# A change to a kernel

A Trainium2 kernel in raw Bass. Each change is traced through the code before it is run; then its result is given, and at the end why.

## The inputs

From the reference program:

~~~python
D_MODEL = 1024
BATCH = 1
SEQ = 256
DEPTH = 2
GRID_W = 64
N_BRANCH = 4
BRANCH_W = 256
HEAD_DIM = 64
ATT_HEADS = 4
ATT_KV_HEADS = 2
ATT_BLOCK = 128
ROPE_THETA = 10000.0
QK_EPS = 1e-6
RW_HEADS = 4
RW_DECAY_LORA = 64
RW_A_LORA = 64
RW_G_LORA = 128
RW_GN_EPS = 64e-5
RW_SIZES = (BRANCH_W, BRANCH_W, BRANCH_W, RW_DECAY_LORA, RW_DECAY_LORA, RW_A_LORA, RW_G_LORA)
RW_COLS = sum(RW_SIZES)
S5_GROUP = 16
S5_GROUPS = BRANCH_W // S5_GROUP
S5_STATE = 64
ML_HEADS = 4
ML_CHUNK = 64
ML_CONV_W = 5
IN_SIZES = (ATT_HEADS * HEAD_DIM, ATT_KV_HEADS * HEAD_DIM, ATT_KV_HEADS * HEAD_DIM, RW_COLS, BRANCH_W,
            2 * BRANCH_W, BRANCH_W, 2 * ML_HEADS, 2 * ML_HEADS, BRANCH_W)
IN_COLS = sum(IN_SIZES)
D_FF = 2816
N_EXPERTS = 8
TOP_K = 2
D_FF_EXPERT = 3584
N_DENSE = (DEPTH + 1) // 2
N_MOE = DEPTH // 2
ALPHA = (2 * DEPTH) ** 0.25
BETA = (8 * DEPTH) ** -0.25
LN_EPS = 1e-5
kernel_name = 'hybrid_gated_parallel_encoder'
~~~

The reference program's inputs, by name, type and shape:

~~~text
x: float32 [1, 256, 1024]
w_in: float32 [2, 1024, 2896]
b_in: float32 [2, 2896]
att_gq: float32 [2, 64]
att_gk: float32 [2, 64]
rw_mix: float32 [2, 2, 1088]
rw_w0: float32 [2, 2, 256]
rw_w2: float32 [2, 2, 64, 256]
rw_a0: float32 [2, 256]
rw_a2: float32 [2, 64, 256]
rw_g2: float32 [2, 128, 256]
rw_kk: float32 [2, 256]
rw_ka: float32 [2, 256]
rw_rk: float32 [2, 4, 64]
rw_ln_g: float32 [2, 256]
rw_ln_b: float32 [2, 256]
s5_lam_re: float32 [2, 2, 16, 64]
s5_lam_im: float32 [2, 2, 16, 64]
s5_log_dt: float32 [2, 2, 16]
s5_b_re: float32 [2, 16, 64, 16]
s5_b_im: float32 [2, 16, 64, 16]
s5_c_re: float32 [2, 2, 16, 16, 64]
s5_c_im: float32 [2, 2, 16, 16, 64]
s5_d: float32 [2, 256]
s5_glu_w: float32 [2, 256, 256]
s5_glu_b: float32 [2, 256]
ml_conv_w: float32 [2, 5, 512]
ml_conv_b: float32 [2, 512]
ml_ib: float32 [2, 2, 4]
ml_fb: float32 [2, 2, 4]
w_gate: float32 [2, 4, 1024, 1024]
b_gate: float32 [2, 4, 1024]
w_branch: float32 [2, 4, 256, 1024]
w_out: float32 [2, 1024, 1024]
ln1_g: float32 [2, 1024]
ln1_b: float32 [2, 1024]
ffn_w1: float32 [1, 1024, 2816]
ffn_w3: float32 [1, 1024, 2816]
ffn_w2: float32 [1, 2816, 1024]
moe_router: float32 [1, 1024, 8]
moe_w1: float32 [1, 8, 1024, 3584]
moe_w3: float32 [1, 8, 1024, 3584]
moe_w2: float32 [1, 8, 3584, 1024]
ln2_g: float32 [2, 1024]
ln2_b: float32 [2, 1024]
~~~

## The kernel

This version passes the check below. Parts that the changes do not touch are left out, as marked.

~~~python
from contextlib import ExitStack
import numpy as np
import concourse.bass as bass
from concourse import mybir
from concourse.alu_op_type import AluOpType as ALU
F32 = mybir.dt.float32
I32 = mybir.dt.int32
U32 = mybir.dt.uint32
ACT = mybir.ActivationFunctionType
AX = mybir.AxisListType.X
P = 128
T = 256
TT = T // P
D = 1024
KT = D // P
DEPTH = 2
# ... lines 17 to 25 left out
ALPHA = (2 * DEPTH) ** 0.25
# ... lines 27 to 31 left out
RING = 4
EX_RING = 7
UNIT = 3 * KT * P
PITCH = T + 4
NTILE = 23
(U0, Q0, K0, V0, R0, RK0, RV0, WD, GL, AIF, MQ0, MV0, MO0) = (0, 2, 4, 5, 6, 8, 10, 12, 13, 14, 15, 19, 21)
# ... lines 38 to 43 stand in the diff
BRANCHES = [br for br, k in MERGE_UNITS if k == 4]
EX_STEPS = DFE // P
STRIP = 64
# ... lines 47 to 49 left out
PV = {}
# ... lines 51 to 55 left out
PM = {}
for _name, _n in [("a2", W), ("g2", W), ("w2", W), ("bre", 2 * P), ("bim", 2 * P), ("cre", 512), ("cim", 512),
                  ("glu", 2 * W), ("router", KT * NE)]:
    PM[_name] = (sum(n for _, n in PM.values()), _n)
NPM = sum(n for _, n in PM.values())
CO = {}
# ... lines 62 to 68 stand in the diff
def constants():
    c = np.zeros((P, NCO), np.float32)
    def put(name, a):
        at, n = CO[name]
        c[:, at:at + n] = np.asarray(a, np.float32).reshape(P, n)
# ... lines 74 to 95 left out
    for d in range(2):
        for lev in range(6):
            s = 1 << lev
            pair = j // (2 * s) == i // (2 * s)
# ... lines 100 to 111 left out
    put("tie", np.broadcast_to([1e6] + [NE - 1 - e for e in range(1, NE)], (P, NE)))
    put("places", np.broadcast_to(np.concatenate([k * np.array(PLACES) for k in (1, 2, 3)]), (P, 3 * NE)))
    put("turn", np.broadcast_to(TURN, (P, NE)))
# ... lines 115 to 121 stand in the diff
    shape = list(a.shape)
    shape[axis] = n
    return a.to_broadcast(shape)
def encoder(nc, A):
    with ExitStack() as ctx:
# ... lines 127 to 130 left out
        banks = [ctx.enter_context(nc.psum_tensor(f"bank{i}", [P, 512], F32)) for i in range(8)]
        RB = 6
        ring = sb("ring", [P, RING, UNIT])
        x_tok = sb("x_tok", [P, TT, D])
        xT = sb("xT", [P, KT, T])
# ... lines 136 to 150 left out
        def area(at, *shape):
            n = int(np.prod(shape))
            assert at + n <= ARENA, (at, shape)
            v = arena[:, at:at + n]
            if len(shape) == 1:
                return v
            names = "abcde"[:len(shape)]
            return v.rearrange(f"p ({' '.join(names)}) -> p {' '.join(names)}", **dict(zip(names, shape)))
        def C(name, k=0, n=None):
            at, m = CO[name]
            return cst[:, at + k:at + (m if n is None else k + n)]
        def V(name, k=0, n=1):
            at, _ = PV[name]
            return pv[:, at + k:at + k + n]
        def M(name, k=0, n=None):
            at, m = PM[name]
# ... lines 167 to 169 left out
        S = {n: sem(n) for n in (
# ... lines 171 to 174 left out
            "rw_sq", "rw_ss", "rw_bonus", "rw_V", "rw_cum", "rw_exp", "rw_feat", "rw_tok", "rw_M", "rw_CT", "rw_P",
            "rw_X", "rw_XT", "rw_Z", "rw_U", "rw_Y", "rw_S", "rw_yc", "rw_ysq", "rw_rs", "rw_done",
            "s5_par", "s5_mag", "s5_c", "s5_bu", "s5_rn", "s5_fr", "s5_cos", "s5_sin", "s5_prod", "s5_read", "s5_poly", "s5_th", "s5_g",
# ... lines 178 to 184 stand in the diff
            "ys_ready", "yT_turned", "ys_lo", "ys_hi",
            "z_filled", "z_init", "z_added", "selw_turned", "y_part", "xs_staged", "xg_gathered",
            "xg_moved", "part_filled")}
        slot_loaded = [sem(f"slot{i}_loaded") for i in range(RING)]
        extra_loaded = [sem(f"extra{i}_loaded") for i in range(EX_RING - RING)]
        issued = {}
        def inc(ins, name):
            issued[name] = issued.get(name, 0) + 1
            return ins.then_inc(S[name], 1)
        def stepper(eng, own):
            def step(ins, name=None, hold=True):
                name = name or own
                inc(ins, name)
                if hold:
                    eng.wait_ge(S[name], issued[name])
            return step
        units = {}
        stream = []
        def slot(u):
            return ring[:, u % RING, :]
        def add_unit(key, src, shape):
            u = len(stream)
            n = int(np.prod(shape))
            names = "abc"[:len(shape)]
            dst = slot(u)[:, 0:n].rearrange(f"p ({' '.join(names)}) -> p {' '.join(names)}",
                                            **dict(zip(names, shape)))
            units[key] = u
            stream.append((key, src, dst))
        first_ff = {}
        for L in range(DEPTH):
            for k, (j, n) in enumerate(IN_UNITS):
                add_unit(("in", L, k), A["w_in"][L, j:j + n].rearrange("n p c -> p n c"), (n, D))
            for br, k in MERGE_UNITS:
# ... lines 218 to 220 left out
                else:
                    add_unit(("branch", L, br), A["w_branch"][L, br], (2, D))
            for k in range(4):
                add_unit(("out", L, k), A["w_out"][L, k], (2, D))
# ... lines 225 to 231 stand in the diff
            u = units[key]
            pe.wait_ge(slot_loaded[u % RING], 16 * slot_uses(u))
            return stream[u][2]
        jobs, job_at = [], {}
        unfilled, filled_at = [], {}
        unit_end = {}
        used_before = {}
# ... lines 239 to 295 left out
        def sums_done(L, br, k):
            return 16 * L + 4 * BRANCHES.index(br) + k + 1
        extra = [area(UNIT * k, UNIT) for k in range(EX_RING - RING)]
# ... lines 299 to 304 stand in the diff
        sel, selw, selwT = area(15396, TT, CAP), area(18640, TT, P), area(15780, T)
        ro = area(16036, 40, 16)
        logitsT = area(16800, T)
        CAPP = 96
        yT = area(17100, 2, KT, CAPP)
# ... lines 310 to 317 stand in the diff
            elif kt % 2 == 0 and tt:
                name, value = ("xT_ready", 4 * (call - 1) + 3) if kt < 4 else ("xT_ready_dve", 2 * (call - 1) + 1)
                eng.wait_ge(S[name], value + kt % 4 // 2)
# ... lines 321 to 328 stand in the diff
        HIDDEN_BANK, HIDDEN_LAST = (0, 1, 0, 1, 0, 1, 4), (3, 3, 2, 2, 2, 2, 7)
        ACTIVE_H = ff_h.rearrange("p a b -> p (a b)")[:, 0:EX_RING * CAP].rearrange("p (a b) -> p a b", a=EX_RING)
# ... lines 331 to 340 left out
        def _(pe):
            releases = {}
            def open_bank(name, release, count=None, bank=None):
                n = len(jobs)
                releases[release] = count or releases.get(release, 0) + 1
                if bank is None:
                    if n >= RB:
                        pe.wait_ge(S[jobs[n - RB][0]], jobs[n - RB][1])
# ... lines 349 to 360 left out
            def unit_ends(key, name):
                unit_end[units[key]] = (name, issued[name])
# ... lines 363 to 378 left out
            def project_first(tt, kts):
                w = unit_wait(pe, ("in", 1, 0))
                if tt == 0 and kts[0] == 0:
                    open_bank(("in", 1, 0), "p_ready", bank=6)
                for kt in kts:
                    wait_xT(pe, 2, tt, kt)
                    for j in range(2):
                        last = mm(banks[6][:, j * T + tt * P:j * T + (tt + 1) * P], w[:, j, kt * P:(kt + 1) * P],
                                  xT[:, kt, tt * P:(tt + 1) * P], start=(tt == kt == j == 0), stop=(kt == KT - 1),
                                  skip_group_check=True)
# ... lines 389 to 391 left out
            def hidden_first(tt, kts):
                u0 = first_ff[0]
                for i in range(2):
                    if tt == 0 and kts[0] == 0:
                        pe.wait_ge(slot_loaded[i], 16 * slot_uses(u0 + i))
                    for g in range(2):
                        for kt in kts:
                            if i == g == 0:
                                wait_xT(pe, 1, tt, kt)
                            last = mm(banks[6 + i][:, g * T + tt * P:g * T + (tt + 1) * P],
                                      ring[:, i, (g * KT + kt) * P:(g * KT + kt + 1) * P],
# ... lines 403 to 409 stand in the diff
                for kt in kts:
                    wait_xT(pe, 3, tt, kt)
                    for c in range(0, P, STRIP):
                        o = tt * P + c
                        last = mm(banks[6][c:c + STRIP, tt * NE:(tt + 1) * NE], xT[:, kt, o:o + STRIP],
                                  M("router", kt * NE, NE), start=(tt == kt == 0), stop=(kt == KT - 1),
# ... lines 416 to 427 stand in the diff
                for k, (j0, n) in list(enumerate(IN_UNITS))[L:]:
                    if j:
                        w = unit_wait(pe, ("in", L, k))
# ... lines 431 to 433 left out
                    for i in range(n):
                        if j == 1:
                            unit_wait(pe, ("in", L, k))
# ... lines 437 to 667 left out
            def s5_read(L, n):
                d, half = n // 2, n % 2
# ... lines 670 to 672 left out
                for k in range(4):
                    for i in range(4):
                        col = (0, 1, 2, 2)[k]
                        last = mm(banks[6 + half][32 * i:32 * i + 32, 0:T],
                                  s5_cc[:, col, (d * S5T + half * 4 + i) * 32:(d * S5T + half * 4 + i + 1) * 32],
                                  s5_pr[k][:, i, :], start=(d == 0 and k == 0), stop=(d == 1 and k == 3),
                                  skip_group_check=True)
# ... lines 680 to 760 left out
            def branch(L, br, quarters, halves=(0, 1), bank=None):
                w = unit_wait(pe, ("branch", L, br))
# ... lines 763 to 780 left out
            def out_projection(L):
                b = [banks[job_at["out", L, k]] for k in range(4)]
                for u in range(4):
                    w = unit_wait(pe, ("out", L, u))
                    pe.wait_ge(S["mg_done"], 4 * L + u + 1)
# ... lines 786 to 788 left out
                    for c, k in order:
                        kt = 2 * u + c
                        last = mm(b[k][:, :], merged[:, kt, (k // 2) * P:(k // 2 + 1) * P],
                                  w[:, c, (k % 2) * 512:(k % 2 + 1) * 512], start=False, stop=(kt == KT - 1),
                                  skip_group_check=True)
                        if kt == KT - 1:
                            fill(last)
                    if u < 3:
                        inc(last, "unit_used")
                    unit_ends(("out", L, u), "unit_used" if u < 3 else "bank_filled")
# ... lines 799 to 838 stand in the diff
                z_start(range(0, 2))
                pe.wait_ge(S["ro_done"], 1)
                b = open_bank(("rank",), "dve_freed", bank=7)
# ... lines 842 to 847 left out
            def z_start(parts):
                for k in parts:
                    residual(banks[2 + k], k // 2, k % 2, False).then_inc(S["z_filled"], 1)
            def experts():
# ... lines 852 to 869 left out
                def block(it, at, n):
                    loads = pe.snap(at * 16)
                    steps = pe.snap(at * EX_RING)
                    def hidden(s):
                        sem_, before = ex_loaded[s]
                        pe.wait_ge(sem_, loads + 16 * (before + 1))
                        pe.wait_ge(S["h_ready"], steps + (h0 + s - HIDDEN_LAST[s] + 1))
                        strips(ex_slot[s], xg, banks[HIDDEN_BANK[s]], n)
                    def down(s):
                        pe.wait_ge(S["h_ready"], steps + (h0 + s + 1))
                        for dt in range(KT):
                            for c in range(0, P, STRIP):
                                o = 2 * D + dt * P + c
                                last = mm(banks[2 + dt // 4][c:c + STRIP, dt % 4 * CAP:dt % 4 * CAP + n],
                                          ex_slot[s][:, o:o + STRIP], ACTIVE_H[:, s, 0:n],
                                          start=(s == 0 and dt % 4 == 0), stop=(s == EX_RING - 1),
                                          skip_group_check=True)
                        last.then_inc(S["unit_used"], 1)
# ... lines 888 to 949 left out
            def strips(w, rhs, bank, n):
                for g in range(2):
                    for kt in range(KT):
                        for c in range(0, P, STRIP):
                            at = (g * KT + kt) * P + c
# ... lines 955 to 985 left out
        def flat(a):
            return a.rearrange("p a b -> p (a b)")
        @block.scalar
        def _(act):
# ... lines 990 to 1048 left out
            def s5_tables(L, part):
                q = lambda k: s5_q[:, k, :]
                if part == 0:
                    act.wait_ge(S["s5_par"], 3 * L + 1)
                    step(f(q(1), V("ldt", 0, 16), ACT.Exp), "s5_mag")
                if part == 1:
                    act.wait_ge(S["s5_par"], 3 * L + 2)
                    step(f(q(5), q(2), ACT.Exp), "s5_mag")
                    act.wait_ge(S["s5_par"], 3 * L + 3)
                    step(f(q(9), q(8), ACT.Sin, scale=3.14159250), "s5_mag")
                    step(f(q(11), q(8), ACT.Abs), None)
                    step(f(q(10), q(11), ACT.Sin, scale=-3.14159250, bias=HALFPI), "s5_mag")
# ... lines 1061 to 1206 left out
            def norm(k, scale):
                f(small[:, 60:61], C("ones", 0, 1), ACT.Sqrt)
                for tt in range(TT):
                    if tt and k < 3:
                        read_xT(k + 1, ((0, 0, (0, 1)),))
                    act.wait_ge(S["ln_sum"], TT * k + tt + 1)
# ... lines 1213 to 1216 left out
            def gate_hidden(s, i, n, bank, first=False, before=0):
                act.wait_ge(S["h_filled"], before + (s + 1))
                if not first:
# ... lines 1220 to 1234 stand in the diff
                for k, kt in enumerate(kts):
                    f(xg[:, kt, :], banks[bank][:, k * CAP:(k + 1) * CAP], ACT.Identity, scale=ln_cols[:, 2, 0, kt:kt + 1],
                      bias=ln_cols[:, 2, 1, kt:kt + 1]).then_inc(S["xg_ready"], 1)
# ... lines 1238 to 1244 left out
                with act.Fori(0, passes) as ps:
                    for e in range(NE):
                        it = act.snap(ps * NE + e)
                        steps = act.snap(it * EX_STEPS)
                        at = act.snap(it * BLOCKS)
                        for s in range(EX_STEPS):
                            b = s // EX_RING
                            if s % EX_RING == 0:
                                if b or e:
                                    act.wait_ge(S["xg_gathered"], at + b)
# ... lines 1255 to 1259 left out
                nc.scalar.copy(ys[0:CAP, 0:512], banks[0][0:CAP, :]).then_inc(S["ys_lo"], 1)
            act.dma_start(pv[:, :], A["pv"][0]).then_inc(S["pv_loaded"], 16)
            act.dma_start(cst[:, 0:EARLY], A["cst"][:, 0:EARLY]).then_inc(S["early_loaded"], 16)
            act.wait_ge(S["x_hi_loaded"], 16)
            act.dma_start(pm[:, :], A["pm"][0]).then_inc(S["pm_loaded"], 16)
# ... lines 1265 to 1286 left out
        def _(dve):
# ... lines 1288 to 1330 left out
            def s5_tables(L, part):
# ... lines 1332 to 1569 left out
            def s5(L):
                q = lambda k: s5_q[:, k, :]
                s5_fraction(L, 0)
                for n in range(4):
                    cos, sin = s5_cos[n % 2], s5_sin[n % 2]
                    d, half = n // 2, n % 2
# ... lines 1576 to 1621 left out
            def mlstm(L):
# ... lines 1623 to 1636 left out
                def weights(h):
                    dve.wait_ge(S["ml_E"], 4 * L + h + 1)
                    dve.wait_ge(S["ml_S"], 4 * L + h + 1)
                    pair = lambda a: a.rearrange("p a b c -> p a (b c)")
# ... lines 1641 to 1677 left out
            def products(L, br, quarters):
                for k in quarters:
                    b = bank_of(dve, ("br", L, br, k))
                    dve.wait_ge(S["mg_gate"], gates_done(L, br, k))
                    dst = flat(merged[:, 2 * k:2 * k + 2, :])
                    t = mg_t if br else mg_t0
                    step(stt(dst if br == 2 else t, gate_chunk(br, k), 1.0, b[:, :], ALU.add, ALU.mult), "mg_sum")
# ... lines 1685 to 1701 stand in the diff
                            o = slice(hf * 512, (hf + 1) * 512)
                            step(stt(x_tok[:, tt, o], sums(tt, hf), ln_mv[:, tt, 0:1], ln_gb[:, 0, o], ALU.subtract,
                                     ALU.mult), hold=hf == 1)
                    dve.wait_ge(S["ln_sd"], TT * k + tt + 1)
                    step(nc.vector.reciprocal(ln_rstd[:, tt:tt + 1], ln_rstd[:, tt:tt + 1]))
                    for hf in range(2):
                        o = slice(hf * 512, (hf + 1) * 512)
                        if k == 3:
                            step(stt(x_tok[:, tt, o], x_tok[:, tt, o], ln_rstd[:, tt:tt + 1], ln_gb[:, 1, o], ALU.mult,
                                     ALU.add), "ln_done", hold=False)
# ... lines 1712 to 1735 stand in the diff
                b = bank_of(dve, ("logits",))
                step(cp(R(1), b[:, 0:16]), "dve_freed")
                for tt in range(TT):
# ... lines 1739 to 1769 left out
            counts, key, place = ro[:, 11, 0:NE], ro[:, 28, 0:NE], ro[:, 28, NE:2 * NE]
# ... lines 1771 to 1804 left out
            def experts():
# ... lines 1806 to 1817 left out
                def expert(it, e):
                    steps = dve.snap(it * EX_STEPS)
                    at = dve.snap(it * BLOCKS)
                    y = yT[:, e % 2, :, :]
                    for s in range(EX_STEPS):
                        b, i = s // EX_RING, s % EX_RING
                        bank = banks[HIDDEN_BANK[i]]
# ... lines 1825 to 1867 left out
                for n, (bank, kts) in enumerate(FIRST_GATHERS[0:2]):
                    dve.wait_ge(S["xg_filled"], n + 1)
                    for k, kt in enumerate(kts):
                        normed(xg, kt, banks[bank][:, k * CAP:(k + 1) * CAP]).then_inc(S["xg_ready"], 1)
                dve.wait_ge(S["xg_ready"], KT)
# ... lines 1873 to 1879 left out
                with dve.Fori(0, passes) as ps:
                    for e in range(NE):
                        expert(dve.snap(ps * NE + e), e)
                    ts(rank9, rank9, PASS, None, ALU.subtract).then_inc(S["rank_moved"], 1)
# ... lines 1884 to 1887 left out
                cp(ys[0:CAP, 512:D], banks[1][0:CAP, :]).then_inc(S["ys_hi"], 1)
# ... lines 1889 to 1895 left out
            for L in range(DEPTH):
# ... lines 1897 to 1901 left out
                norm(2 * L, lambda tt, hf: bank_of(dve, ("out", L, 2 * tt + hf))[:, :], 0.5, "ln_z")
                if L == 0:
                    dve.wait_ge(S["ln_cols_loaded"], 16)
# ... lines 1905 to 1911 stand in the diff
                    router()
                    experts()
                    norm(3, final_sums, 1.0)
        @block.sync
        def _(sp):
            def load(u, end=None):
                _, src, dst = stream[u]
                if u >= RING:
                    name, value = unit_end[u - RING]
                    sp.wait_ge(S[name], value)
                sp.dma_start(dst, src).then_inc(slot_loaded[u % RING], 16)
            first = stream[0][2]
            sp.dma_start(xT[:, 0:4, :], A["xT"][:, 0:4, :]).then_inc(S["x_lo_loaded"], 16)
# ... lines 1925 to 1942 stand in the diff
                if s >= len(extra):
                    name, value = unit_end[first_ff[1] + s - len(extra) - RING]
                    sp.wait_ge(S[name], value)
                sp.dma_start(ex_slot[s], A["moe"][0, s]).then_inc(ex_loaded[s][0], 16)
            def expert_unit(steps, s, src):
                sp.wait_ge(S["unit_used"], steps + (used_before["experts"] + s - EX_RING + 1))
                sp.dma_start(ex_slot[s % EX_RING], src).then_inc(ex_loaded[s % EX_RING][0], 16)
            all_units = A["moe"].rearrange("e s p c -> (e s) p c")
            def one_pass(ps):
                for s in range(EX_RING, EX_STEPS):
                    expert_unit(ps * (NE * EX_STEPS), s, A["moe"][0, s])
                for e in range(1, NE):
                    unit = sp.value_load(ex_id[0:1, e:e + 1], min_val=0, max_val=NE - 1) * EX_STEPS
                    with sp.Fori(0, BLOCKS) as b:
                        steps = sp.snap((ps * NE + e) * EX_STEPS + b * EX_RING)
                        for i in range(EX_RING):
                            sp.wait_ge(S["unit_used"], steps + (used_before["experts"] + i - EX_RING + 1))
# ... lines 1960 to 1962 left out
            sp.wait_ge(S["passes_ready"], 1)
            sp.wait_ge(S["ids_ready"], 1)
# ... lines 1965 to 1971 left out
            for n in range(2 * TT):
                tt, o = n // 2, slice((n % 2) * 512, (n % 2 + 1) * 512)
                sp.wait_ge(S["ln_done"], n + 1)
                sp.dma_start(A["out"][tt * P:(tt + 1) * P, o], x_tok[:, tt, o]).then_inc(S["stored"], 16)
            sp.wait_ge(S["stored"], 16 * 2 * TT)
        @block.gpsimd
        def _(pool):
            nc.gpsimd.memset(proj[:, :, 0:2], 0.0)
            nc.gpsimd.memset(proj[:, :, 2 + T:PITCH], 0.0).then_inc(S["pads_zeroed"], 1)
            pool.dma_start(ln_cols[:, :, :, :], A["ln_cols"]).then_inc(S["ln_cols_loaded"], 16)
            pool.wait_ge(S["ml_done"], 1)
            pool.dma_start(pv[:, :], A["pv"][1]).then_inc(S["pv2_loaded"], 16)
            pool.dma_start(pm[:, :], A["pm"][1]).then_inc(S["pm2_loaded"], 16)
            pool.wait_ge(S["mg_done"], 4)
# ... lines 1986 to 1988 left out
            pool.dma_start(ln_gb[:, :, :], A["ln"].partition_broadcast(P)).then_inc(S["lnp_loaded"], 16)
# ... lines 1990 to 2008 left out
def tables(a):
    f = np.float32
    cols = in_columns()
    flat = cols.reshape(-1)
# ... lines 2013 to 2025 left out
    out["w_out"] = a["w_out"].reshape(DEPTH, 4, 2, P, D).transpose(0, 1, 3, 2, 4)
    def mlp(w1, w3, w2):
# ... lines 2028 to 2034 stand in the diff
                               for n in ("ln1", "ln2")]).transpose(3, 0, 1, 2)
    out["xT"] = a["x"][0].T.reshape(KT, P, T).transpose(1, 0, 2)
# ... lines 2037 to 2039 left out
    for L in range(DEPTH):
        def put(name, x, table=pv, at=PV):
            o, n = at[name]
            table[L, :, o:o + n] = x
# ... lines 2044 to 2056 left out
        for name, key in (("a0", "rw_a0"), ("kk", "rw_kk"), ("ka", "rw_ka"), ("rk", "rw_rk"), ("lng", "rw_ln_g"),
                          ("lnb", "rw_ln_b"), ("s5d", "s5_d"), ("glub", "s5_glu_b"), ("lre", "s5_lam_re"),
                          ("lim", "s5_lam_im"), ("convb", "ml_conv_b"), ("bgate", "b_gate")):
# ... lines 2060 to 2073 left out
        for name, key in (("bre", "s5_b_re"), ("bim", "s5_b_im")):
# ... lines 2075 to 2080 left out
        for name, key in (("cre", "s5_c_re"), ("cim", "s5_c_im")):
# ... lines 2082 to 2092 left out
def kernel(**inputs):
# ... lines 2094 to 2097 left out
    A, arrays = {}, {}
    for name, a in data.items():
        arrays[f"in_{name}"] = a
        A[name] = nc.dram_tensor(f"in_{name}", a.shape, mybir.dt.from_np(a.dtype), kind="ExternalInput").ap()
    A["out"] = nc.dram_tensor("out_x", (T, D), F32, kind="ExternalOutput").ap()
# ... lines 2103 to 2105 left out
~~~

## The check

Each version is built for the chip and then run in the instruction-level simulator with its race detector on. The run must end, and the outputs must be finite and agree with the reference within bounds. A version can fail by a data race, a semaphore race, a deadlock, NaN or inf, wrong values, a read of memory that it has not written, or a refusal by the build. The simulator fills memory that was never written with NaN and refuses most reads of bytes that still belong to an earlier tile.

## Change 1, to the kernel above

~~~diff
--- before.py
+++ after.py
@@ -38,6 +38,7 @@
 ROW_I, ROW_F = 64, 96
 IN_UNITS = [(0, 2)] + [(j, 3) for j in range(2, NTILE, 3)]
 FF_STEPS = DFF // P
+FF_PAIRS = FF_STEPS // 2
 MERGE_UNITS = [(2, 0), (2, 1), (2, 2), (2, 3), (2, 4), (0, 0), (0, 1), (0, 2), (0, 3), (1, 0), (1, 1), (1, 2), (1, 3),
                (0, 4), (3, 0), (1, 4), (3, 1), (3, 2), (3, 3), (3, 4)]
 GATES = [u for u in MERGE_UNITS if u[1] < 4]
@@ -62,7 +63,7 @@
 for _name, _n in [("trow", T), ("eps", 8), ("ones", P), ("ident", P), ("mean64", P), ("sum64", P), ("rot", P), ("cos", T), ("sin", T), ("cmask", 4 * CH),
                   ("lmask", 12 * CH), ("reset", T), ("win", 2 * 3 * P), ("before", P),
                   ("cap", CAP), ("eye64", CH), ("e8", NE), ("tie", NE), ("places", 3 * NE), ("skip", NE), ("turn", NE),
-                  ("resid", 2 * P)]:
+                  ("resid", 3 * P)]:
     CO[_name] = (sum(n for _, n in CO.values()), _n)
 NCO = sum(n for _, n in CO.values())
 EARLY = CO["ident"][0]
@@ -115,7 +116,7 @@
     put("skip", np.broadcast_to(PASS - np.array(PLACES), (P, NE)))
     put("e8", np.broadcast_to(np.arange(NE), (P, NE)))
     put("eps", np.broadcast_to([1e-6, 64e-5, 1e-5, np.pi / 2, 1.0, 4e-5, MAGIC, -MAGIC], (P, 8)))
-    put("resid", np.concatenate([ALPHA * np.eye(P), 2 * ALPHA * np.eye(P)], 1))
+    put("resid", np.concatenate([ALPHA * np.eye(P), 2 * ALPHA * np.eye(P), -ALPHA * np.eye(P)], 1))
     return c
 def bc(ap, axis, n):
     a = ap.unsqueeze(axis)
@@ -178,7 +179,8 @@
             "s5_glu", "s5_done",
             "ml_conv", "ml_tanh", "ml_qk", "ml_f", "ml_ln", "ml_rows", "ml_col", "ml_v", "ml_S", "ml_D", "ml_E",
             "ml_W", "ml_em", "ml_h", "ml_done", "ml_o", "ml_stored", "ml_G",
-            "mg_gate", "mg_sum", "mg_done", "ln_sum", "ln_sd", "ln_z", "ln_z2", "ln_done", "dn_half", "h_filled", "h_silu",
+            "x_sums", "up_sums", "up_freed", "gate_summed", "dn_sums", "dn_part",
+            "mg_gate", "mg_sum", "mg_done", "ln_sum", "ln_sd", "ln_z", "ln_z2", "ln_done", "h_filled", "h_silu",
             "h_ready", "y_lo", "y_hi",
             "ro_done", "ro_diff", "ro_exp", "sel_ready", "xg_filled", "xg_ready", "sc_filled",
             "wT_ready", "passes_ready", "ids_ready", "rank_moved",
@@ -225,7 +227,9 @@
             first_ff[L] = len(stream)
             if L == 0:
                 for s in range(FF_STEPS):
-                    add_unit(("ff", s), A["ffn"][s].unsqueeze(1), (1, UNIT))
+                    add_unit(("ff", s), A["ffn_up"][s].unsqueeze(1), (1, 2 * D))
+                for p in range(FF_PAIRS):
+                    add_unit(("down", p), A["ffn_down"][p], (2, D))
         def slot_uses(u):
             return u // RING + 1
         def unit_wait(pe, key):
@@ -299,6 +303,12 @@
         ln_gb = area(9216, 2, D)
         ln_bs, ln_mv, ln_rstd = area(11264, TT, 2, 6), area(11288, TT, 2), area(11292, TT)
         ff_sl, ff_h = area(11300, 2, T), area(11812, 4, T)
+        up_sum = [area(9216, 4, 512), area(12836, 4, 512)]
+        x_sum, h_all = area(7168, 4, 4, P), area(1536, FF_STEPS, T)
+        h_sum = area(0, 2, 4, P)
+        up_mix = area(14884, 7, P)
+        dn_sum = area(7168, 4, 512)
+        dn_mix = [area(9216, 512), area(12836, 512), area(13348, 512)]
         xg, xg_next = area(12836, KT, CAP), area(13604, KT, CAP)
         ys_part, x_cols = area(14372, 2 * P), area(14628, TT, 2 * P)
         ys = area(12836, D)
@@ -310,8 +320,8 @@
         z_sum = xT.rearrange("p k t -> p (k t)").rearrange("p (a d) -> p a d", a=TT)
         nine = [area(16676 + 20 * k, TT, NE + 2) for k in range(3)]
         rank9, choice9, weight9 = (a[:, :, 0:NE + 1] for a in nine)
-        def resid(doubled):
-            return C("resid", P * doubled, P)
+        def resid(kind):
+            return C("resid", P * kind, P)
         def wait_xT(eng, call, tt, kt):
             if kt % 4 == 0 and not tt:
                 eng.wait_ge(S["xT_ready"], 4 * (call - 1) + kt // 4 + 1)
@@ -321,8 +331,12 @@
         FILL_GATES = {0: (0, 3), 1: (1, 0), 2: (1, 1), 3: (1, 2), 4: (1, 3)}
         ROWS_LEVEL, TOKENS_LEVEL = 3, (1, 2)
         S5_BU_AT, S5_READ_AT, S5_ANGLE_AT = 1, {6: 0, 8: 1, 10: 2}, {1: 0, 3: 1, 5: 2, 7: 3}
-        S5_TABLES_AT, S5_WEIGHTS_AT = (4, 7, 12), 16
+        S5_TABLES_AT, S5_WEIGHTS_AT = (0, 2, 4), 6
         BRANCH_DONE = [("at_done", 4), ("rw_done", 1), ("s5_done", 1), ("ml_done", 1)]
+        UP_BANKS = ((0, 1), (2, 3))
+        DOWN_BANK = {"P1": 0, "P2": 4, "P3": 6, "P4": 5, "P5": 7, "P6": 1, "P7": 2}
+        DOWN_FIRST = ("P1", "P2", "P4", "P5", "P6", "P3", "P7")
+        DOWN_LAST = ("P1", "P2", "P6", "P5", "P3", "P7", "P4")
         FINAL_BANK = (4, 5, 7, 3)
         FIRST_GATHERS = ((0, (0, 1, 2, 3)), (1, (4, 5)), (7, (6, 7)))
         BLOCKS = EX_STEPS // EX_RING
@@ -403,7 +417,8 @@
                                       xT[:, kt, tt * P:(tt + 1) * P], start=(tt == kt == g == 0), stop=(kt == KT - 1),
                                       skip_group_check=True)
                     if tt:
-                        last.then_inc(S["h_filled"], 1)
+                        inc(last, "h_filled")
+                        unit_ends(("ff", i), "h_filled")
             def route_first(tt, kts):
                 if tt == 0 and kts[0] == 0:
                     open_bank(("logits",), "dve_freed", bank=6)
@@ -416,12 +431,12 @@
                                   skip_group_check=True)
                 if tt:
                     fill(last, ("logits",))
-            def residual(bank, tt, hf, doubled):
+            def residual(bank, tt, hf, kind, first=True):
                 for q in range(4):
                     for c in range(0, P, STRIP):
                         o = tt * P + c
-                        last = mm(bank[c:c + STRIP, q * P:(q + 1) * P], xT[:, 4 * hf + q, o:o + STRIP], resid(doubled),
-                                  start=(q == 0), stop=False, skip_group_check=True)
+                        last = mm(bank[c:c + STRIP, q * P:(q + 1) * P], xT[:, 4 * hf + q, o:o + STRIP], resid(kind),
+                                  start=(first and q == 0), stop=False, skip_group_check=True)
                 return last
             def project(L):
                 j = 2 * L
@@ -799,40 +814,67 @@
             def all_banks_free():
                 for n in range(max(0, len(jobs) - RB), len(jobs)):
                     pe.wait_ge(S[jobs[n][0]], jobs[n][1])
-            def h_products(w, bank):
-                for g in range(2):
-                    for kt in range(KT):
-                        last = mm(bank[:, g * T:(g + 1) * T], w[:, (g * KT + kt) * P:(g * KT + kt + 1) * P],
-                                  xT[:, kt, :], start=(kt == 0), stop=(kt == KT - 1))
-                last.then_inc(S["h_filled"], 1)
+            def hidden(n):
+                w = unit_wait(pe, ("ff", n))[:, 0, :]
+                a, b = (banks[k] for k in UP_BANKS[n % 2])
+                if n >= 4:
+                    pe.wait_ge(S["up_freed"], n - 3)
+                def product(out, left, right):
+                    for k in range(4):
+                        last = mm(out, left[:, k * P:(k + 1) * P], right[:, k, :], start=(k == 0), stop=(k == 3))
+                    return last
+                quarter = lambda g, half: w[:, (2 * g + half) * 512:(2 * g + half + 1) * 512]
+                x = lambda half, tt: xT[:, 4 * half:4 * half + 4, tt * P:(tt + 1) * P]
+                at = lambda bank, k: bank[:, k * P:(k + 1) * P]
+                sums = up_sum[n % 2]
+                product(at(a, 0), quarter(0, 0), x(0, 0))
+                product(at(a, 1), quarter(0, 1), x(1, 0))
+                pe.wait_ge(S["x_sums"], 1)
+                product(at(b, 0), quarter(1, 1), x_sum[:, 3])
+                pe.wait_ge(S["up_sums"], n - 1)
+                product(at(b, 1), sums[:, 0], x_sum[:, 0])
+                product(at(a, 2), sums[:, 1], x_sum[:, 1])
+                product(at(b, 2), sums[:, 2], x_sum[:, 2])
+                inc(product(at(a, 3), sums[:, 3], x(1, 1)), "h_filled")
+                unit_ends(("ff", n), "h_filled")
+            def down(p):
+                w = unit_wait(pe, ("down", p))
+                h = lambda odd, tt: h_all[:, 2 * p + odd, tt * P:(tt + 1) * P]
+                half = lambda odd, hf: w[:, odd, hf * 512:(hf + 1) * 512]
+                sums, w_sums = h_sum[:, p % 2], up_sum[p % 2]
+                sides = {"P1": (h(0, 0), half(0, 0)), "P2": (h(1, 0), half(1, 0)), "P3": (sums[:, 3], half(1, 1)),
+                         "P4": (h(1, 1), w_sums[:, 3]), "P5": (sums[:, 0], w_sums[:, 0]),
+                         "P6": (sums[:, 1], w_sums[:, 1]), "P7": (sums[:, 2], w_sums[:, 2])}
+                end = p == FF_PAIRS - 1
+                if p == 0:
+                    pe.wait_ge(S["up_freed"], FF_STEPS - 3)
+                for k, name in enumerate(DOWN_LAST if end else DOWN_FIRST):
+                    if k == 2:
+                        pe.wait_ge(S["dn_sums"], p + 1)
+                    if p == 0 and name == "P7":
+                        pe.wait_ge(S["up_freed"], FF_STEPS - 2)
+                    left, right = sides[name]
+                    last = mm(banks[DOWN_BANK[name]][:, :], left, right,
+                              start=(p == 0 and name in ("P1", "P6", "P7")), stop=end, skip_group_check=True)
+                    if end:
+                        inc(last, "dn_part")
+                if not end:
+                    inc(last, "unit_used")
+                unit_ends(("down", p), "dn_part" if end else "unit_used")
             def dense():
-                assert (FF_STEPS - 2) % 4 == 0 and len(jobs) % RB == 0
-                u0 = first_ff[0]
-                assert u0 % RING == 0 and FF_STEPS % 4 == 2
-                used_before["dense"] = issued["unit_used"]
-                def hidden(s, i):
-                    pe.wait_ge(slot_loaded[i], 16 * (u0 // RING + 1) + (s - i) * 4)
-                    pe.wait_ge(S["h_ready"], s - 1)
-                    h_products(ring[:, i, :], banks[6 + i % 2])
-                def down(s, i, last_step=False):
-                    pe.wait_ge(S["h_ready"], s + 1)
-                    for k in range(4):
-                        last = mm(banks[2 + k][:, :], ff_h[:, i, (k // 2) * P:(k // 2 + 1) * P],
-                                  ring[:, i, 2 * D + (k % 2) * 512:2 * D + (k % 2 + 1) * 512],
-                                  start=False, stop=last_step, skip_group_check=True)
-                        if last_step and k == 1:
-                            last.then_inc(S["dn_half"], 1)
-                    last.then_inc(S["unit_used"], 1)
+                assert len(jobs) % RB == 0 and first_ff[0] % RING == 0
                 all_banks_free()
-                for k in range(4):
-                    residual(banks[2 + k], k // 2, k % 2, False)
-                down(0, 0)
-                with pe.Fori(0, FF_STEPS - 2, 4) as s:
-                    for i in range(4):
-                        hidden(s + i + 2, (i + 2) % 4)
-                        down(s + i + 1, (i + 1) % 4)
-                down(FF_STEPS - 1, (FF_STEPS - 1) % 4, True)
-                issued["unit_used"] += FF_STEPS
+                residual(banks[DOWN_BANK["P2"]], 0, 0, 0)
+                residual(banks[DOWN_BANK["P4"]], 1, 0, 0)
+                for n in range(2, FF_STEPS):
+                    hidden(n)
+                    if n == 3:
+                        pe.wait_ge(S["h_ready"], 2)
+                        residual(banks[DOWN_BANK["P3"]], 0, 1, 0)
+                        residual(banks[DOWN_BANK["P3"]], 1, 1, 2, first=False)
+                        residual(banks[DOWN_BANK["P5"]], 1, 1, 0)
+                for p in range(FF_PAIRS):
+                    down(p)
             def router():
                 assert len(jobs) % RB == 0
                 all_banks_free()
@@ -1220,15 +1262,15 @@
                     act.wait_ge(S["h_ready"], before + (s - 1))
                 f(ff_sl[:, i % 2, 0:n], bank[:, 0:n], ACT.Silu).then_inc(S["h_silu"], 1)
             def dense():
-                for s in range(2):
-                    gate_hidden(s, s, T, banks[6 + s], first=True)
-                for s in range(2, FF_STEPS):
-                    gate_hidden(s, s, T, banks[6 + s % 2])
-                    if s == S5_TABLES_AT[0]:
-                        act.wait_ge(S["pv2_loaded"], 16)
-                        s5_tables(1, 0)
-                    if s == S5_TABLES_AT[1]:
-                        s5_tables(1, 1)
+                for n in range(2):
+                    gate_hidden(n, n, T, banks[6 + n], first=True)
+                for n in range(2, FF_STEPS):
+                    act.wait_ge(S["gate_summed"], n - 1)
+                    act.wait_ge(S["h_ready"], n - 1)
+                    f(ff_sl[:, n % 2, :], flat(up_mix[:, 0:2, :]), ACT.Silu).then_inc(S["h_silu"], 1)
+                act.wait_ge(S["pv2_loaded"], 16)
+                s5_tables(1, 0)
+                s5_tables(1, 1)
             def experts():
                 act.wait_ge(S["xg_filled"], 3)
                 bank, kts = FIRST_GATHERS[2]
@@ -1685,17 +1727,39 @@
                     if br != 2:
                         step(tt_(dst, dst, t, ALU.add), "mg_done" if br == NBR - 1 else None)
             def dense_sums(tt, hf):
-                if tt:
-                    dve.wait_ge(S["unit_used"], used_before["dense"] + FF_STEPS)
-                return banks[2 + 2 * tt + hf][:, :]
+                return dn_sum[:, 2 * tt + hf, :]
+            def down_mix(k):
+                P_ = lambda name: banks[DOWN_BANK[name]][:, :]
+                u2, u3, u4 = dn_mix
+                c = lambda n: dn_sum[:, n, :]
+                if k == 0:
+                    dve.wait_ge(S["dn_part"], 2)
+                    step(tt_(c(0), P_("P1"), P_("P2"), ALU.add), hold=False)
+                    dve.wait_ge(S["dn_part"], 3)
+                    step(tt_(u2, P_("P1"), P_("P6"), ALU.add))
+                if k == 1:
+                    dve.wait_ge(S["dn_part"], 4)
+                    step(tt_(u4, u2, P_("P5"), ALU.add))
+                    dve.wait_ge(S["dn_part"], 5)
+                    step(tt_(c(1), u4, P_("P3"), ALU.add))
+                if k == 2:
+                    dve.wait_ge(S["dn_part"], 6)
+                    step(tt_(u3, u2, P_("P7"), ALU.add))
+                    dve.wait_ge(S["dn_part"], 7)
+                    step(tt_(c(2), u3, P_("P4"), ALU.add), hold=False)
+                    step(tt_(c(3), u3, P_("P5"), ALU.add))
             def final_sums(tt, hf):
                 dve.wait_ge(S["sc_filled"], tt + 1)
                 return banks[FINAL_BANK[2 * tt + hf]][:, :]
             def norm(k, sums, scale, name=None):
                 for tt in range(TT):
                     for hf in range(2):
+                        if k == 1 and tt == 0:
+                            down_mix(hf)
                         step(nc.vector.bn_stats(ln_bs[:, tt, hf, :], sums(tt, hf)), hold=hf == 1)
                     step(nc.vector.bn_aggr(ln_mv[:, tt, :], flat(ln_bs[:, tt, :, :])), "ln_sum")
+                    if k == 1 and tt == 0:
+                        down_mix(2)
                     if k == 3:
                         dve.wait_ge(S["lnp_loaded"], 16)
                         for hf in range(2):
@@ -1712,24 +1776,84 @@
                         else:
                             step(ts(x_tok[:, tt, o], sums(tt, hf), ln_mv[:, tt, 0:1], ln_rstd[:, tt:tt + 1], ALU.subtract,
                                     ALU.mult), name, hold=False)
-            def gate_hidden(s, i, n, bank, before=None):
-                dve.wait_ge(S["h_silu"], s + 1)
-                if before is not None:
-                    dve.wait_ge(S["unit_used"], s - 3 + before)
-                tt_(ff_h[:, i, 0:n], ff_sl[:, i % 2, 0:n], bank[:, n:2 * n], ALU.mult).then_inc(S["h_ready"], 1)
+            def x_sums():
+                b11, b12, b21, b22 = (xT[:, 4 * half:4 * half + 4, tt * P:(tt + 1) * P] for half in range(2)
+                                      for tt in range(2))
+                t = lambda k: x_sum[:, k]
+                dve.wait_ge(S["xT_ready"], 4)
+                dve.wait_ge(S["xT_ready_dve"], 2)
+                step(tt_(t(2), b22, b12, ALU.subtract), hold=False)
+                step(tt_(t(0), b12, b11, ALU.subtract))
+                step(tt_(t(1), b22, t(0), ALU.subtract))
+                step(tt_(t(3), b21, t(1), ALU.subtract), "x_sums", hold=False)
+            def loaded(key):
+                u = units[key]
+                dve.wait_ge(slot_loaded[u % RING], 16 * slot_uses(u))
+                return stream[u][2]
+            def up_sums(n):
+                w = loaded(("ff", n))[:, 0, :]
+                a11, a12, a21, a22 = (w[:, 512 * k:512 * (k + 1)] for k in range(4))
+                s_ = lambda k: up_sum[n % 2][:, k]
+                step(tt_(s_(2), a11, a21, ALU.subtract), hold=False)
+                step(tt_(s_(0), a21, a22, ALU.add))
+                step(tt_(s_(1), s_(0), a11, ALU.subtract))
+                step(tt_(s_(3), a12, s_(1), ALU.subtract), "up_sums", hold=False)
+            def down_sums(p):
+                w = loaded(("down", p))
+                b11, b12, b21, b22 = (w[:, odd, hf * 512:(hf + 1) * 512] for odd in range(2) for hf in range(2))
+                t = lambda k: up_sum[p % 2][:, k]
+                a11, a21, a12, a22 = (h_all[:, 2 * p + odd, tt * P:(tt + 1) * P] for odd in range(2) for tt in range(2))
+                s_ = lambda k: h_sum[:, p % 2, k]
+                step(tt_(t(2), b22, b12, ALU.subtract), hold=False)
+                step(tt_(s_(2), a11, a21, ALU.subtract), hold=False)
+                step(tt_(s_(0), a21, a22, ALU.add), hold=False)
+                step(tt_(t(0), b12, b11, ALU.subtract))
+                step(tt_(s_(1), s_(0), a11, ALU.subtract), hold=False)
+                step(tt_(t(1), b22, t(0), ALU.subtract))
+                step(tt_(s_(3), a12, s_(1), ALU.subtract), hold=False)
+                step(tt_(t(3), b21, t(1), ALU.subtract), "dn_sums", hold=False)
+            def up_mixed(n):
+                dve.wait_ge(S["h_filled"], n + 1)
+                a, b = (banks[k] for k in UP_BANKS[n % 2])
+                part = lambda bank, k, m=1: bank[:, k * P:(k + m) * P]
+                pair = lambda bank, k: part(bank, k, 2).rearrange("p (a t) -> p a t", a=2)
+                step(tt_(up_mix[:, 0:3:2, :], bc(part(a, 0), 1, 2), pair(a, 1), ALU.add))
+                step(tt_(up_mix[:, 3:5, :], bc(up_mix[:, 2, :], 1, 2), pair(b, 1), ALU.add))
+                step(tt_(up_mix[:, 1, :], up_mix[:, 3, :], part(a, 3), ALU.add), "gate_summed", hold=False)
+                step(tt_(up_mix[:, 5:7, :], bc(up_mix[:, 4, :], 1, 2), pair(b, 0), ALU.add), "up_freed", hold=False)
             def dense():
-                for s in range(4):
-                    gate_hidden(s, s, T, banks[6 + s % 2])
-                for s in range(4, FF_STEPS):
-                    gate_hidden(s, s % 4, T, banks[6 + s % 2], used_before["dense"])
-                    if s == S5_TABLES_AT[0]:
+                x_sums()
+                for n in range(2, 4):
+                    up_sums(n)
+                for n in range(2):
+                    dve.wait_ge(S["h_silu"], n + 1)
+                    tt_(h_all[:, n, :], ff_sl[:, n % 2, :], banks[6 + n][:, T:2 * T], ALU.mult).then_inc(S["h_ready"], 1)
+                for n in range(2, FF_STEPS):
+                    up_mixed(n)
+                    if n + 2 < FF_STEPS:
+                        up_sums(n + 2)
+                    else:
+                        dve.wait_ge(S["h_ready"], 2 * (n + 3 - FF_STEPS))
+                        down_sums(n + 2 - FF_STEPS)
+                    dve.wait_ge(S["up_freed"], n - 1)
+                    dve.wait_ge(S["h_silu"], n + 1)
+                    tt_(h_all[:, n, :], ff_sl[:, n % 2, :], flat(up_mix[:, 5:7, :]), ALU.mult).then_inc(S["h_ready"], 1)
+                dve.wait_ge(S["h_ready"], FF_STEPS)
+                for p in range(FF_PAIRS):
+                    if p + 2 < FF_PAIRS:
+                        dve.wait_ge(*down_done(p))
+                        down_sums(p + 2)
+                    if p == S5_TABLES_AT[0]:
                         dve.wait_ge(S["pv2_loaded"], 16)
                         params(1)
-                    if s in S5_TABLES_AT:
-                        s5_tables(1, S5_TABLES_AT.index(s))
-                    if s == S5_WEIGHTS_AT:
+                    if p in S5_TABLES_AT:
+                        s5_tables(1, S5_TABLES_AT.index(p))
+                    if p == S5_WEIGHTS_AT:
                         dve.wait_ge(S["pm2_loaded"], 16)
                         output_weights(1)
+            def down_done(p):
+                name, value = unit_end[units["down", p]]
+                return S[name], value
             def router():
                 R = lambda k: ro[:, k, :]
                 w2_ = lambda a: a.rearrange("p (t e) -> p t e", t=2)
@@ -1905,7 +2029,6 @@
                 read_xT(2 * L + 1)
                 if L == 0:
                     dense()
-                    dve.wait_ge(S["dn_half"], 1)
                     norm(1, dense_sums, 1.0, "ln_z2")
                     read_xT(2)
                 else:
@@ -1925,18 +2048,7 @@
             sp.dma_start(first[:, 0, :], A["w_in"][0, 0]).then_inc(S["w0_loaded"], 16)
             sp.dma_start(xT[:, 4:KT, :], A["xT"][:, 4:KT, :]).then_inc(S["x_hi_loaded"], 16)
             sp.dma_start(first[:, 1, :], A["w_in"][0, 1]).then_inc(slot_loaded[0], 16)
-            u0, u1 = first_ff[0], first_ff[0] + FF_STEPS
-            for s in range(FF_STEPS):
-                unit_end[u0 + s] = ("unit_used", used_before["dense"] + s + 1)
-            for u in range(1, u0 + 4):
-                load(u)
-            fours = A["ffn"][4:4 * (FF_STEPS // 4)].rearrange("(q i) p c -> q i p c", i=4)
-            with sp.Fori(0, FF_STEPS // 4 - 1) as q:
-                for i in range(4):
-                    sp.wait_ge(S["unit_used"], used_before["dense"] + 4 * q + i + 1)
-                    sp.dma_start(ring[:, i, :], fours[bass.ds(q, 1), i].rearrange("o p c -> p (o c)"))\
-                        .then_inc(slot_loaded[i], 16)
-            for u in range(u0 + 4 * (FF_STEPS // 4), first_ff[1]):
+            for u in range(1, first_ff[1]):
                 load(u)
             sp.wait_ge(S["ml_done"], DEPTH)
             for s in range(EX_RING):
@@ -2028,7 +2140,9 @@
         n = w1.shape[-1] // P
         up = [w.reshape(KT, P, n, P).transpose(2, 1, 0, 3).reshape(n, P, D) for w in (w1, w3)]
         return np.concatenate(up + [w2.reshape(n, P, D)], 2)
-    out["ffn"] = mlp(a["ffn_w1"][0], a["ffn_w3"][0], a["ffn_w2"][0])
+    ffn = mlp(a["ffn_w1"][0], a["ffn_w3"][0], a["ffn_w2"][0])
+    out["ffn_up"] = ffn[:, :, 0:2 * D]
+    out["ffn_down"] = ffn[:, :, 2 * D:].reshape(FF_PAIRS, 2, P, D).transpose(0, 2, 1, 3)
     out["moe"] = np.stack([mlp(a["moe_w1"][0, e], a["moe_w3"][0, e], a["moe_w2"][0, e]) for e in range(NE)])
     out["ln"] = np.stack([a["ln2_g"][-1], a["ln2_b"][-1]])
     out["ln_cols"] = np.stack([np.stack([a[n + x][L].reshape(KT, P) for x in ("_g", "_b")]) for L in range(DEPTH)
~~~

### Trace

1. Hunks in order.
 - Constants: `FF_PAIRS` = 11 (`FF_STEPS` = 22). "resid" grows to 3·P, with a −ALPHA block.
 - Semaphores: adds `x_sums, up_sums, up_freed, gate_summed, dn_sums, dn_part`; drops `dn_half`.
 - Stream: 22 "ff" units (2·D) and 11 "down" units (2, D).
 - Arena: `up_sum` 9216..11264 and 12836..14884; `x_sum` and `dn_sum` 7168..9216; `h_all` 1536..7168; `h_sum` 0..1024; `up_mix` 14884..15780; `dn_mix` 9216, 12836, 13348, each 512 wide.
 - `S5_TABLES_AT`, `UP_BANKS`, `DOWN_BANK` and the two orders.
 - PE: `hidden_first` counts `h_filled`; `residual` takes a kind; `hidden`, `down` and `dense` are rewritten.
 - ACT: `dense` reads `up_mix`.
 - DVE: `down_mix`, `x_sums`, `up_sums`, `down_sums`, `up_mixed`, `dense`, `down_done`.
 - SP: plain `load` for every unit. Host: `ffn_up`, `ffn_down`.

2. Algebra of the up stage. `s_(0..3)` are a21+a22, s0−a11, a11−a21, a12−s1. `t(0..3)` are b12−b11, b22−t0, b22−b12, b21−t1. Bank a holds P1, P2, P6, P3 and bank b holds P4, P5, P7. `up_mixed` gives slots 0 = P1+P2, 2 = P1+P6, 3 = slot 2+P5, 4 = slot 2+P7, 1 = slot 3+P3, and 5 and 6 = slot 4+{P4, P5}. These are the gate for both token halves and the up half, so the identity holds. Each `product` group stops before the next starts; a start in the same bank clears bits, not data, as the Trainium skill's PSUM page says.

3. Up-stage counts. `hidden_first` leaves `h_filled` = 2, and `hidden(2)` makes 3, which `up_mixed(2)` awaits. `hidden(4)` reuses banks 0 and 1 after `up_freed` ≥ 1, that is `up_mixed(2)`. At n = 21 it needs `up_freed` ≥ 18, that is `up_mixed(19)`. `up_sums(n + 2)` overwrites `up_sum[n % 2]` only after `h_filled` ≥ n+1. ACT waits `gate_summed` ≥ n−1, and DVE waits `h_silu` ≥ n+1 before the product, so the next `up_mixed` cannot overtake the Silu read. These close.

4. Ring. `first_ff[0]` is a multiple of 4 by the assert. Load of ff n waits `unit_end` of ff n−4, set by `h_filled`. PE reaches that increment only after `pe.wait_ge(S["up_sums"], n - 1)`, so DVE's reads of the slot are covered too. Down unit p is released by `unit_used` (the last by `dn_part` 7), after `dn_sums` ≥ p+1. The mapping of `ex_slot` after the longer stream is in lines left out.

5. Is there a cycle in the down stage? `down_sums(0)` and `(1)` run at n = 20 and 21, with `h_ready` ≥ 2 and 4. Afterwards DVE waits `down_done(p)` and makes sums p+2, and PE has sums p+1 already. ACT's S5 tables wait `s5_par`, stepped by DVE at p = 0 and 2. No cycle appears.

6. Down banks. P1 (bank 0) and P6 (bank 1) follow `up_freed` ≥ 19, which is `up_mixed(20)`; P7 (bank 2) follows 20, which is `up_mixed(21)`. Residuals in banks 6 and 7 follow `h_ready` ≥ 2. P2 carries R00, P4 carries R10, P5 carries R11, and P3 carries R01−R11. So C12 = P1+P6+P5+P3 ends with R01 alone, and C22 with R11. This closes.

7. Operands: `step(tt_(u2, P_("P1"), P_("P6"), ALU.add))`, `c(0)` and the first add of `up_mixed` take two PSUM tensors. The Trainium skill's PSUM page says a VectorE instruction may take at most one and that the chip reads the second as zeros with no error. On silicon these values are wrong. Whether the build or simulator enforces the rule is not shown, so this stays a real second risk.

8. Scratch at the end of the down stage. The last pair is p = 10, with `w_sums` = `up_sum[10 % 2]` = `up_sum[0]` = 9216..11264. `down_sums(10)` wrote `t(0)` into `up_sum[0][:, 0]`, words 9216..9728. The reader is `"P5": (sums[:, 0], w_sums[:, 0])`.
 `DOWN_LAST` is P1, P2, P6, P5, P3, P7, P4, each with `inc(last, "dn_part")`, so P6 gives 3 and P5 gives 4.

9. Does anything write 9216..9728 before `dn_part` reaches 4? `u2, u3, u4 = dn_mix`, and `u2` is `area(9216, 512)`. In `down_mix(0)`:
 `dve.wait_ge(S["dn_part"], 3)`
 `step(tt_(u2, P_("P1"), P_("P6"), ALU.add))`
 The wait for 4 stands only in `down_mix(1)`, after that write. So DVE overwrites T1 after P6 while PE's P5 streams the same 512 words as its moving operand.

10. Can another wait order them? At p = 9 and 10 the DVE `dense` loop skips `down_done`, since p+2 < 11 fails. `norm(1)` calls `down_mix(0)` first. On PE, the only wait inside `down(10)` at k = 2 is `dn_sums` ≥ 11, before P6; P5 has none. P5 is issued straight after P6, so the overlap is also likely in time. Nothing orders the read and the write.

11. Other scratch. `u3` at 12836 and `u4` at 13348 lie in `up_sum[1]`, last read by `down(9)`, which is finished before `dn_part` 1. `dn_sum` covers `x_sum`, last read by `hidden(21)`. Both close. When `ln_gb` is loaded over 9216 depends on lines left out.

12. Weighing. The write of `u2` against P5's read of `w_sums[:, 0]` is an unordered access pair on every schedule. The double PSUM operand is met earlier but has no printed check behind it. The forecast is that the race detector reports a data race at the first `down_mix`; a build refusal over the two PSUM inputs is second.

Verdict before the run: it fails with a data race (chance of passing: 4 in 100).

### Result

The version was refused by the build.

~~~text
AssertionError: tensor_tensor: in0 and in1 cannot both be in PSUM; an instruction reads at most one non-scalar input from PSUM (copy one to SBUF first)
  line 1328, in encoder: @block.vector
  line 2031, in _: dense()
  line 1832, in dense: up_mixed(n)
  line 1820, in up_mixed: step(tt_(up_mix[:, 0:3:2, :], bc(part(a, 0), 1, 2), pair(a, 1), ALU.add))
~~~

## Trying a fix

Step 7 found it: line 1820 gives `part(a, 0)` and `pair(a, 1)`, both PSUM, as in0 and in1. `down_mix` repeats the slip twice with "P1". P1 needs an SBUF copy in each place. The `u2` race of steps 9 and 10 is mended too.

~~~diff
--- before.py
+++ after.py
@@ -309,5 +309,5 @@
         up_mix = area(14884, 7, P)
         dn_sum = area(7168, 4, 512)
-        dn_mix = [area(9216, 512), area(12836, 512), area(13348, 512)]
+        dn_mix = [area(13860, 512), area(12836, 512), area(13348, 512)]
         xg, xg_next = area(12836, KT, CAP), area(13604, KT, CAP)
         ys_part, x_cols = area(14372, 2 * P), area(14628, TT, 2 * P)
@@ -1735,7 +1735,8 @@
                 if k == 0:
                     dve.wait_ge(S["dn_part"], 2)
-                    step(tt_(c(0), P_("P1"), P_("P2"), ALU.add), hold=False)
+                    step(cp(c(3), P_("P1")))
+                    step(tt_(c(0), c(3), P_("P2"), ALU.add), hold=False)
                     dve.wait_ge(S["dn_part"], 3)
-                    step(tt_(u2, P_("P1"), P_("P6"), ALU.add))
+                    step(tt_(u2, c(3), P_("P6"), ALU.add))
                 if k == 1:
                     dve.wait_ge(S["dn_part"], 4)
@@ -1818,5 +1819,6 @@
                 part = lambda bank, k, m=1: bank[:, k * P:(k + m) * P]
                 pair = lambda bank, k: part(bank, k, 2).rearrange("p (a t) -> p a t", a=2)
-                step(tt_(up_mix[:, 0:3:2, :], bc(part(a, 0), 1, 2), pair(a, 1), ALU.add))
+                step(cp(up_mix[:, 1, :], part(a, 0)))
+                step(tt_(up_mix[:, 0:3:2, :], bc(up_mix[:, 1, :], 1, 2), pair(a, 1), ALU.add))
                 step(tt_(up_mix[:, 3:5, :], bc(up_mix[:, 2, :], 1, 2), pair(b, 1), ALU.add))
                 step(tt_(up_mix[:, 1, :], up_mix[:, 3, :], part(a, 3), ALU.add), "gate_summed", hold=False)
~~~

Each add now has one PSUM input. `up_mix` slot 1 is free after the awaited `h_silu` and is rewritten by the third add; `c(3)` is free until `down_mix(2)`. `u2` at 13860..14372 lies in `up_sum[1]`, last read by `down(9)`, finished before `dn_part` 1. The remaining risk is arena use and slot counts in lines left out, such as the load of `ln_gb` over 9216. A pass is somewhat likelier than not. Chance of passing: 66 in 100.

The patched version passed the check.

The pass confirms that the three adds with two PSUM inputs are legal once P1 is copied, and that nothing else stops the check; nothing was run on a chip. The patch cures the refusal for the check. It adds two lines of held DVE copies: one runs in each of the 20 calls of `up_mixed` (n = 2 to 21), and the other once in `down_mix(0)`. Moving `u2` to 13860 removes the race of steps 9 and 10 by the code, but no run tested that hunk alone.

## Why change 1 failed

The builder allows a `tensor_tensor` at most one non-scalar input from PSUM, the limit that the Trainium skill's PSUM page states for VectorE. `bc` only broadcasts, so it leaves a bank view in PSUM. Before the change the dense stage kept to the rule: `gate_hidden` multiplied `ff_sl`, in SBUF, by one bank, and `dense_sums` passed a single bank to `bn_stats`.

The second fault, which no run showed, falls under another rule: scratch may be overwritten only where its last read is ordered before the write, here by a wait that counts P5 or a later matmul.

On a chip. The build refuses this version, so no program exists and nothing reaches a chip.

The trace in hindsight. Step 7 named all three illegal adds and the exact limit, then left them as "a real second risk" because "Whether the build or simulator enforces the rule is not shown". Step 12 ranked them below the race. Yet the check includes a refusal by the build, and any build refusal comes before the simulator can see a race. Two PSUM views in one `tt_` were certain on every schedule, so this had to rank first.

The race of steps 8 to 10 is sound from the code, though no run showed it. Step 11 had already shown that `up_sum[1]`, where the patch puts `u2`, is free by then.

To carry over. When a change adds VectorE instructions that combine matmul products, resolve every non-scalar input of each one through its lambdas and broadcasts to a memory. At most one may be in PSUM. The builder refuses a `tensor_tensor` with two, ahead of any race found in the same code.
